# A change to a kernel

A Trainium2 kernel in raw Bass. Each change is traced through the code before it is run; then its result is given, and at the end why.

## The inputs

From the reference program:

~~~python
D_MODEL = 1024
BATCH = 1
SEQ = 512
DEPTH = 1
MIX_WIDTH = D_MODEL
ATT_WIDTH = MIX_WIDTH // 2
GMLP_WIDTH = MIX_WIDTH - ATT_WIDTH
ATT_HEAD_DIM = 64
N_ATT_HEADS = ATT_WIDTH // ATT_HEAD_DIM
N_GMLP_GROUPS = 8
GMLP_GROUP_DIM = GMLP_WIDTH // N_GMLP_GROUPS
CHUNK = 128
Q_BLOCK = 128
D_FF = 2816
CONV_WIDTH = 3
EPS = 1e-6
Q_END = ATT_WIDTH
K_END = 2 * ATT_WIDTH
V_END = 3 * ATT_WIDTH
U_END = V_END + GMLP_WIDTH
G_END = U_END + GMLP_WIDTH
IN_COLS = G_END + N_ATT_HEADS
CHUNK_2 = 64
LEFT_CHUNKS = 8
BAND = (LEFT_CHUNKS + 1) * CHUNK_2
MLA_HEADS = 8
MLA_Q_RANK = 256
MLA_KV_RANK = 128
MLA_NOPE = 64
MLA_ROPE = 32
MLA_QK = MLA_NOPE + MLA_ROPE
MLA_V = 64
ROPE_THETA = 10000.0
CA_HEADS = 8
CA_HEAD_DIM = 64
REL_CLIP = 128
D_MIX = MLA_HEADS * MLA_V + CA_HEADS * CA_HEAD_DIM
D_IN = MLA_Q_RANK + MLA_KV_RANK + MLA_ROPE + 3 * CA_HEADS * CA_HEAD_DIM
N_MOD = 6
NEG_INF = -1e30
_drawn_inputs = setup_inputs
def setup_inputs(seed=0):
    out = dict(first_inputs(seed))
    for name, value in second_inputs(seed + 1).items():
        if name != "x":
            out[name + "_2"] = value
    return out
def setup_inputs(seed=0):
    import zlib
    import numpy as np
    out = dict(_drawn_inputs(seed))
    spreads = {}
    factors = {'norm_mix_g': 3.442,
     'gmlp_norm_g': 8.0,
     'norm_ffn_g': 4.451,
     'conv_b': 8.0,
     'g_attn_norm_2': 6.946,
     'g_q_latent_2': 8.0,
     'g_kv_latent_2': 5.34,
     'g_mla_q_2': 8.0,
     'g_mla_k_2': 8.0,
     'g_ca_q_2': 8.0,
     'g_ca_k_2': 8.0,
     'conv_b_2': 17.98,
     'g_mlp_norm_2': 6.337}
    for name, (base, spread) in spreads.items():
        noise = np.random.default_rng([zlib.crc32(name.encode()), seed]).standard_normal(out[name].shape)
        drawn = base * np.exp(spread * noise) if base else spread * noise
        out[name] = __import__('jax').numpy.asarray(drawn.astype(out[name].dtype))
    for name, factor in factors.items():
        out[name] = (out[name] * factor).astype(out[name].dtype)
    return out
~~~

## The kernel

This version passes the check below. Parts that the changes do not touch are left out, as marked.

~~~python
from contextlib import ExitStack
import numpy as np
import concourse.bass as bass
from concourse import mybir
ALU = mybir.AluOpType
ACT = mybir.ActivationFunctionType
F32 = mybir.dt.float32
F32R = mybir.dt.float32r
BF16 = mybir.dt.bfloat16
I32 = mybir.dt.int32
AX_X = mybir.AxisListType.X
P = 128
D = 1024
T = 512
KD = D // P
TB = T // P
HEADS = 8
HD = 64
PAIRS = HEADS // 2
# ... lines 20 to 23 left out
MLA_QK = 96
# ... lines 25 to 28 left out
CHUNK = 2048
# ... lines 30 to 36 left out
H = T // 2
# ... lines 38 to 44 left out
BASE1 = {}
BASE2 = {}
at = 0
for name, count in STREAM1:
    BASE1[name] = at
# ... lines 50 to 53 left out
    BASE2[name] = at
# ... lines 55 to 67 left out
def build(nc, xT, cols_in, stream1, down1, stream2, down2, ada, c_row, w_spatial_T, b_spatial_rows, positions, rel_rows, outT):
    ctx = ExitStack()
    with ctx:
        def sem(name):
# ... lines 72 to 78 stand in the diff
            return slice(H * j, H * j + H)
# ... lines 80 to 103 left out
        def col(name, j=0):
            return cols[:, bass.ds(COLS[name][0] + j, 1)]
# ... lines 106 to 111 left out
        with ExitStack() as s:
            v1 = sb("v1", [P, TB, 512], F32, s)
            u_sb = sb("u_sb", [P, 4, T], F32, s)
            q1 = sb("q1", [P, PAIRS, T], F32, s)
# ... lines 116 to 125 stand in the diff
            bsp = sb("bsp", [P, 4, P], F32, s)
            vsum = sb("vsum", [P, TB * HEADS], F32, s)
            vrs = sb("vrs", [P, TB * HEADS], F32, s)
            neg_max1 = sb("neg_max1", [P, 32], F32, s)
            row_sum1 = sb("row_sum1", [P, 32], F32, s)
            ident1 = sb("ident1", [P, P], F32, s)
# ... lines 132 to 138 left out
        with ExitStack() as s:
            qlh = sb("qlh", [P, 2, T], F32R, s)
            qll = sb("qll", [P, 2, T], F32R, s)
            kvh = sb("kvh", [P, T], F32R, s)
# ... lines 143 to 150 stand in the diff
            ident_b2 = sb("ident_b2", [P, P], BF16, s)
            flip = sb("flip", [P, P], F32, s)
            flip_r = sb("flip_r", [P, P], F32R, s)
            ones96 = sb("ones96", [P, P], F32, s)
# ... lines 155 to 157 left out
            sq2 = [sb(f"sq2{b}", [P, T], F32, s) for b in range(2)]
            sqk = [sb(f"sqk{b}", [P, T], F32, s) for b in range(2)]
            with ExitStack() as s2:
# ... lines 161 to 168 stand in the diff
        landed = [sem(f"landed{s}") for s in range(2)]
        hi_done = sem("hi_done")
        hi_first, lo_first = sem("hi_first"), sem("lo_first")
        lo_done = sem("lo_done")
# ... lines 173 to 175 left out
        rel_landed = [sem(f"rel_landed{b}") for b in range(2)]
        rel_high, rel_low = sem("rel_high"), sem("rel_low")
        out_done = sem("out_done")
        setup1, setup2 = sem("setup1"), sem("setup2")
        c_landed, csil_done, csil_moved = sem("c_landed"), sem("csil_done"), sem("csil_moved")
# ... lines 181 to 190 left out
            s.mm, s.h = sems(name, "mm", "h")
# ... lines 192 to 195 left out
            s.mm, s.base, s.tap, s.conv, s.silu, s.gated, s.hi, s.lo = sems(name, "mm", "base", "tap", "conv", "silu", "gated", "hi", "lo")
# ... lines 197 to 201 left out
        p1 = Stage()
        p1.mm, p1.act, p1.dve = sems("p1", "mm", "act", "dve")
        p2 = Stage()
        p2.mm, p2.dve = sems("p2", "mm", "dve")
        forget = Stage()
        forget.act, forget.dve = sems("forget", "act", "dve")
        decay = Stage()
        decay.hi, decay.dve, decay.head = sems("decay", "hi", "dve", "head")
        gate = Stage()
        gate.sq, gate.sum, gate.rstd, gate.done = sems("gate", "sq", "sum", "rstd", "done")
        mixing = Stage()
        mixing.mm, mixing.bias, mixing.done = sems("mixing", "mm", "bias", "done")
        att = Stage()
        att.qk, att.max, att.exp, att.rinv, att.norm, att.pt, att.ptc, att.pv = sems("att", "qk", "max", "exp", "rinv", "norm", "pt", "ptc", "pv")
        heads = Stage()
        heads.hi, heads.lo = sems("heads", "hi", "lo")
        mix = Stage()
        mix.hi, mix.lo = sems("mix", "hi", "lo")
        trig = Stage()
        trig.dve, trig.act, trig.row = sems("trig", "dve", "act", "row")
# ... lines 222 to 224 left out
        head = Stage()
        head.sq, head.ss, head.root, head.rstd, head.pre, head.done = sems("head", "sq", "ss", "root", "rstd", "pre", "done")
        lat = Stage()
        lat.hi, lat.lo = sems("lat", "hi", "lo")
        P1 = {"u": [1, 2, 8, 9], "vg0": 3, "vg": [4, 5, 6, 7], "f": 10, "v0": 11, "v": [12, 13, 14, 15],
              "q": [16, 18, 20, 22], "k": [17, 19, 21, 23]}
# ... lines 231 to 236 stand in the diff
        def job_m(hd, which):
            return 2 + 2 * PAIRS + 2 * hd + which
        N_SQ = {}
        for x in range(2 + 2 * PAIRS + 2 * HEADS):
            N_SQ[x] = x + 1 + (x >= JOB_QL)
# ... lines 242 to 264 stand in the diff
            k = (None, 4, 0)[a] + p
            return xh[:, k, :], xl[:, k, :]
        CSIL_HALVES = [ss_final, bank[7]]
        c_raw = k1[:, 0:D // T, :].rearrange("p k t -> p (k t)")
        q1_room = [q1[:, b, 0:H] for b in range(4)]
        def norm_tile(x):
# ... lines 271 to 278 stand in the diff
            def chunk(source, j, n, slot, width, first=False):
                if not first:
                    sp.wait_ge(lo_done, n - 1)
                sp.dma_start(raw[slot][:, 0:width], source[bass.ds(j * P, P), :]).then_inc(landed[slot], 16)
# ... lines 283 to 324 left out
        def _(pool):
# ... lines 326 to 381 left out
            constant(pool.memset(chunk_b[0:64, 64:P], MASKED))
# ... lines 383 to 395 stand in the diff
            lows(base + 4, BASE2["mkv"])
            for hd in range(2, HEADS):
# ... lines 398 to 401 left out
        def _(act):
# ... lines 403 to 414 left out
            def split_quarter(n, x, used, value):
                m, w = n + 2, CHUNK // 4
                if x == 0:
                    act.wait_ge(used, value)
                    act.wait_ge(landed[m % 2], 16 * (m // 2 + 1))
                ins = act.activation(wh[m % 2][:, w * x:w * x + w], raw[m % 2][:, w * x:w * x + w], ACT.Copy)
                if x == 3:
                    ins.then_inc(hi_done, 1)
# ... lines 423 to 435 left out
            def norm_high(norm, eps, shift=None, aside=()):
                for x in range(2 * KD):
# ... lines 438 to 443 left out
                    if shift is None:
                        act.activation(xh[:, k, half(j)], norm_tile(x), ACT.Copy).then_inc(norm.hi, 1)
# ... lines 446 to 475 stand in the diff
                square(norm, m, res.h, WHOLE + x + 1, WHOLE + x + 1, half(j))
# ... lines 477 to 568 left out
            act.activation(dec_q[:, :], dec_all[:, :], ACT.Copy).then_inc(decay.hi, 1)
            split_next(5, p1.mm, P1["v0"])
            split_next(6, p1.mm, P1["v"][3])
            def queries(p):
                act.wait_ge(p1.mm, P1["q"][p])
                act.activation(q1[:, p, :], (bank[0] if p == 0 else NEXT_BANK)[:, :], ACT.Copy, scale=HD ** -0.5).then_inc(p1.act, 1)
# ... lines 575 to 591 stand in the diff
            def sines():
# ... lines 593 to 595 left out
                act.activation(q_trig[64:96, :], turn[64:96, :], ACT.Sin, bias=halfpi_c[64:96, :], scale=-1.0).then_inc(trig.act, 1)
                act.activation(k_trig[0:64, :], turn[0:64, :], ACT.Sin, bias=halfpi_c[0:64, :], scale=-1.0).then_inc(trig.act, 1)
# ... lines 598 to 603 left out
            def load_rel(hd):
                if hd >= 2:
                    act.wait_ge(rel_low, hd - 1)
                src = bass.AP(rel_rows.tensor, hd * REL_LEN, [[1, P], [1, T - 64]])
                act.dma_start(rel[hd % 2][:, 0:T - 64], src).then_inc(rel_landed[hd % 2], 16)
                src = bass.AP(rel_rows.tensor, hd * REL_LEN + T - 64, [[1, 64], [1, 64]])
                act.dma_start(rel[hd % 2][0:64, T - 64:T], src).then_inc(rel_landed[hd % 2], 16)
# ... lines 611 to 648 left out
            for p in range(PAIRS + 1):
# ... lines 650 to 656 left out
                if p:
                    for which in range(2):
                        x = job_c(p - 1, which)
# ... lines 660 to 669 stand in the diff
                        x = job_m(hd, which)
                        act.wait_ge(head.ss, x - 3 if hd else x - which)
                        if which == 0:
                            head_square(sq2[hd % 2][:, :], bank[m_bank(hd)][:, :], P2["mq"][hd])
                        else:
                            head_square(sqk[hd % 2][0:64, :], bank[m_bank(hd) + 1][0:64, :], P2["mk"][hd])
                if hd:
# ... lines 677 to 686 stand in the diff
            residual_down(res_down2, None, BASE2["down"])
        @block.vector
        def _(dve):
# ... lines 690 to 739 left out
            def residual_out(res, norm, gain, ada_too):
                zero(norm, ss_acc)
# ... lines 742 to 747 stand in the diff
                    piece(res, norm, gain, x)
# ... lines 749 to 775 left out
            def up(L, ada_too):
# ... lines 777 to 807 left out
                four_tiles(KF // 2 - 1, 1 if ada_too else 0)
            def heads_low(a, p):
                high, low = head_tiles(a, p)
# ... lines 811 to 834 stand in the diff
                    dve.wait_ge(mix.hi, e0 + e + 1)
                    dve.tensor_tensor(xl[:, tile0 + e, :], source(e)[:, :], xh[:, tile0 + e, :].bitcast(F32), ALU.subtract).then_inc(mix.lo, 1)
# ... lines 837 to 883 left out
            for t in range(4):
# ... lines 885 to 887 left out
                dve.wait_ge(mixing.bias, t + 1)
                dve.tensor_tensor(scratch[t][:, :], scratch[t][:, :], u_sb[:, t, :], ALU.mult).then_inc(mixing.done, 1)
            def keys(p):
                dve.wait_ge(p1.mm, P1["k"][p])
                dve.tensor_copy(k1[:, p, :], (bank[1] if p == 0 else NEXT_BANK)[:, :]).then_inc(p1.dve, 1)
# ... lines 893 to 912 stand in the diff
            residual_out(res_out1, norm_ffn, None, True)
            norm_tiles(norm_ffn, lambda k: col("ffn_g", k), None, lambda: piece(res_out1, norm_ffn, None, 3))
# ... lines 915 to 977 left out
            for p in range(PAIRS):
                for which, (out, g) in enumerate(((cq, "cq_g"), (ck, "ck_g"))):
                    r = head_rstd(job_c(p, which))
                    dve.scalar_tensor_tensor(out[:, p, :], bank[c_bank(p) + which][:, :], col(g), r[:, :], ALU.mult, ALU.mult).then_inc(head.done, 1)
            for t in range(TB):
                dve.wait_ge(p2.mm, P2["v"][t])
                dve.tensor_copy(v2[:, t, :], V2_BANKS[t][:, :]).then_inc(p2.dve, 1)
# ... lines 985 to 991 stand in the diff
                        mla_values(t)
                tile = bank[m_bank(hd)]
                r = head_rstd(job_m(hd, 0))
                dve.tensor_tensor(mq[:, hd, :], tile[:, :], q_trig, ALU.mult).then_inc(head.pre, 1)
                dve.wait_ge(head.pre, 4 + 2 * hd)
                dve.tensor_tensor(mq[:, hd, :], mq[:, hd, :], r[:, :], ALU.mult).then_inc(head.done, 1)
                tile = bank[m_bank(hd) + 1]
# ... lines 999 to 1005 stand in the diff
# ... lines 1006 to 1008 left out
        def _(pe):
            def split_product(out, lhs, rhs, first, last):
                for n, (a, b) in enumerate(((0, 0), (0, 1), (1, 0))):
                    ins = pe.matmul(out, lhs[a], rhs[b], start=first and n == 0, stop=last and n == 2)
                return ins
            def weights(slot, a, b):
                return wh[slot][:, a:b], wl[slot][:, a:b]
# ... lines 1016 to 1033 left out
            def tokens_tiles(banks, order, slots, n0, mm, ready=None):
                for c in range(2):
                    pe.wait_ge(lo_done, n0 + c + 1)
                    for t in order:
                        if c == 0 and ready is not None:
                            ready(t)
                        for kk in range(4):
                            k = 4 * c + kk
                            ins = split_product(banks[t][:, :], inputs(k, P * t, P * t + P), weights(slots[c], 512 * kk, 512 * kk + 512),
                                                k == 0, k == KD - 1)
                        if c == 1 or t == order[-1]:
                            ins.then_inc(mm, 1)
# ... lines 1046 to 1080 stand in the diff
                high, low = head_tiles(a, k)
                return high[:, t0:t1], low[:, t0:t1]
            def first_out(base, a, k):
                for e in range(2):
                    c = PAIR_COLS * k + P * e
# ... lines 1086 to 1102 stand in the diff
                    ins = first_out(base, a, k)
                    if k == PAIRS - 1:
                        ins.then_inc(res.mm, 2)
                def inputs(k, t0, t1):
                    return mixed(a, k, t0, t1)
                for m in range(2, WHOLE):
                    n = base + m // 2
# ... lines 1110 to 1116 stand in the diff
                for x, (m, j, b) in enumerate(PIECES):
# ... lines 1118 to 1204 left out
            for t in range(4):
                for c in range(TB):
                    for g in (2 * t, 2 * t + 1):
                        a = HD * (g % 2)
                        ins = pe.matmul(MIX_BANKS[t][a:a + HD, P * c:P * c + P], vg[:, c, HD * g:HD * g + HD], wsT[:, g, :], start=True, stop=True)
                ins.then_inc(mixing.mm, 1)
            n = BASE1["qk"]
            pe.wait_ge(lo_done, n + 1)
# ... lines 1213 to 1253 stand in the diff
            base = N1 + N_DOWN
            def head_sum(job, out, ones_of, squares):
                pe.wait_ge(head.sq, N_SQ[job])
                for n, sq in enumerate(squares):
                    ins = pe.matmul(out[:, :], ones_of[:, :], sq[:, :], start=n == 0, stop=n == len(squares) - 1)
                ins.then_inc(head.ss, 1)
# ... lines 1260 to 1295 left out
            def pairs_taken(t):
                if t == 2:
                    pair_sums(PAIRS - 1)
# ... lines 1299 to 1359 stand in the diff
def pair_chunks(w):
# ... lines 1361 to 1374 left out
def kernel(**inputs):
# ... lines 1376 to 1381 left out
    for quadrant in range(4):
        wf[:, 32 * quadrant:32 * quadrant + HEADS] = w[:, 2560:2568]
    qk = np.concatenate([np.concatenate([w[:, P * p:P * p + P], w[:, 512 + P * p:512 + P * p + P]], 1) for p in range(PAIRS)], 1)
# ... lines 1385 to 1396 left out
    mkv = pad_columns(np.concatenate([wk, wkv[:, :, HD:].reshape(P, 512)], 1), CHUNK)
# ... lines 1398 to 1425 left out
    for quadrant in range(4):
# ... lines 1427 to 1433 left out
    scale = f32(MLA_QK ** -0.5)
# ... lines 1435 to 1438 left out
    arrays = {
# ... lines 1440 to 1447 left out
        "w_spatial_T": f["w_spatial"][0].transpose(2, 0, 1).reshape(P, HEADS * P),
        "b_spatial_rows": np.repeat(f["b_spatial"][0].reshape(4, 2, 1, P), HD, axis=2).transpose(1, 2, 0, 3).reshape(P, 4 * P),
# ... lines 1450 to 1456 stand in the diff
        args[name] = nc.dram_tensor(name, a.shape, mybir.dt.from_np(a.dtype), kind="ExternalInput").ap()
# ... lines 1458 to 1461 left out
~~~

## The check

Each version is built for the chip and then run in the instruction-level simulator with its race detector on. The run must end, and the outputs must be finite and agree with the reference within bounds. A version can fail by a data race, a semaphore race, a deadlock, NaN or inf, wrong values, a read of memory that it has not written, or a refusal by the build. The simulator fills memory that was never written with NaN and refuses most reads of bytes that still belong to an earlier tile.

## Change 1, to the kernel above

~~~diff
--- before.py
+++ after.py
@@ -72,7 +72,8 @@
             return ctx.enter_context(nc.semaphore(name))
         def sb(name, shape, dt=F32, scope=ctx):
             return scope.enter_context(nc.sbuf_tensor(name, shape, dt))
-        bank = [ctx.enter_context(nc.psum_tensor(f"bank{b}", [P, 512], F32)) for b in range(8)]
+        psum = ctx.enter_context(nc.psum_tensor("psum", [P, 8, 512], F32))
+        bank = [psum[:, b, :] for b in range(8)]
         SS_BANKS = bank[2:4]
         SS_FINAL = bank[6]
         def half(j):
@@ -116,10 +117,10 @@
             k1 = sb("k1", [P, PAIRS, T], F32, s)
             dec_q = sb("dec_q", [P, T], F32R, s)
             dec_all = sb("dec_all", [P, T], F32, s)
-            dec_k = [sb(f"dec_k{b}", [P, T], F32R, s) for b in range(2)]
+            dec_k = [sb(f"dec_k{b}", [P, T], F32R, s) for b in range(4)]
             lf = [sb(f"lf{b}", [P, T], F32, s) for b in range(2)]
-            prob1 = [sb(f"prob1{b}", [P, T], F32, s) for b in range(4)]
-            probT1 = [sb(f"probT1{b}", [P, T], F32, s) for b in range(2)]
+            prob1 = [sb(f"prob1{b}", [P, 2, T], F32, s) for b in range(3)]
+            probT1 = [sb(f"probT1{b}", [P, 2, T], F32, s) for b in range(2)]
             oh = sb("oh", [P, PAIRS, T], F32R, s)
             csil = sb("csil", [P, D], F32, s)
             wsT = sb("wsT", [P, HEADS, P], F32, s)
@@ -143,8 +144,8 @@
             kvl = sb("kvl", [P, T], F32R, s)
             k_rope = sb("k_rope", [P, T], F32, s)
             v2 = sb("v2", [P, TB, 512], F32, s)
-            prob2 = [sb(f"prob2{b}", [P, T], F32, s) for b in range(4)]
-            probT2 = [sb(f"probT2{b}", [P, T], F32, s) for b in range(2)]
+            prob2 = [sb(f"prob2{b}", [P, 2, T], F32, s) for b in range(3)]
+            probT2 = [sb(f"probT2{b}", [P, 2, T], F32, s) for b in range(2)]
             neg_max2 = sb("neg_max2", [P, 64], F32, s)
             row_sum2 = sb("row_sum2", [P, 64], F32, s)
             ident2 = sb("ident2", [P, P], F32, s)
@@ -161,8 +162,8 @@
                 cq = sb("cq", [P, PAIRS, T], F32, s2)
                 ck = sb("ck", [P, PAIRS, T], F32, s2)
                 rel = [sb(f"rel{b}", [P, T], F32, s2) for b in range(2)]
-                rel_h = [sb(f"rel_h{b}", [P, T], F32R, s2) for b in range(2)]
-                rel_l = [sb(f"rel_l{b}", [P, T], F32R, s2) for b in range(2)]
+                rel_h = [sb(f"rel_h{b}", [P, T], F32R, s2) for b in range(4)]
+                rel_l = [sb(f"rel_l{b}", [P, T], F32R, s2) for b in range(4)]
             with ExitStack() as s2:
                 mq = sb("mq", [P, HEADS, T], F32, s2)
                 mk = sb("mk", [P, HEADS, T], F32, s2)
@@ -231,6 +232,7 @@
         P2 = {"kv": 1, "rope": 2, "ql": [3, 4], "q": [5, 7, 9, 11], "k": [6, 8, 10, 12], "v0": 13, "v": [14, 15, 16, 17],
               "mq": [18 + 2 * x for x in range(HEADS)], "mk": [19 + 2 * x for x in range(HEADS)], "mv": [34, 35, 36, 37]}
         V2_BANKS = bank[4:6] + bank[0:2]
+        MV_BANKS = bank[4:6] + bank[2:4]
         JOB_KV, JOB_QL = 0, 1
         def job_c(p, which):
             return 2 + 2 * p + which
@@ -242,23 +244,28 @@
         def c_bank(p):
             return (6, 4, 0)[p % 3]
         def m_bank(hd):
-            return 2 * (hd % 3)
-        UNITS = HEADS * TB
-        PAIR_UNITS = 2 * TB
-        Q_STEPS = TB
-        NORM_LAG = 2
+            return (2, 0, 4)[hd % 3]
+        STEPS = PAIRS * TB
+        NORM_LAG = 1
+        TURN_LAG = 2
         LAG = 3
-        S_BANKS = [[bank[0], bank[2], bank[1]], [bank[2], bank[7], bank[0], bank[1]], [bank[0], bank[1], bank[7], bank[2]]]
-        NEXT_BANK = bank[7]
-        HEADS_BANKS = bank[5:7]
+        NEXT_BANK = bank[3]
+        TURN_BANKS = psum[:, 4:6, :]
+        HEADS_BANKS = bank[6:8]
         MIX_BANKS = [bank[4], bank[7], bank[5], bank[6]]
-        FIRST_OUT = bank[0:2]
+        FIRST_OUT = bank[2:4]
         OUT_BANKS = bank[3:7]
         PIECES = [(KD - 2, 0, OUT_BANKS[2]), (KD - 1, 0, OUT_BANKS[3]), (KD - 2, 1, OUT_BANKS[0]), (KD - 1, 1, OUT_BANKS[1])]
         WHOLE = KD - 2
         DOWN_PIECES = [bank[5], bank[7]]
-        def unit(a, u):
-            return a * UNITS + u
+        def unit(a, step):
+            return a * STEPS + step
+        def width(step):
+            return P * (step % TB + 1)
+        def scores_banks(a, V):
+            if a == 0:
+                return [bank[(2 * V + e) % 3] for e in range(2)]
+            return [bank[b] for b in ((2, 3), (0, 1))[V % 2]]
         def head_tiles(a, p):
             if a == 0:
                 return oh[:, p, :], ol[:, p, :]
@@ -271,8 +278,6 @@
             return scratch[2 + x % 2][:, half(x // 2 % 2)]
         def sq_room(n):
             return scratch[n // 2 % 2][:, half(n % 2)] if n < KD else q1_room[n % 4]
-        def scores_bank(a, U):
-            return S_BANKS[a][U % len(S_BANKS[a])]
         block = ctx.enter_context(nc.Block())
         @block.sync
         def _(sp):
@@ -383,13 +388,13 @@
             for t in rel:
                 constant(pool.memset(t[64:P, T - 64:T], MASKED))
             def rel_parts(hd):
-                b = hd % 2
-                pool.wait_ge(rel_landed[b], 32 * (hd // 2 + 1))
-                if hd >= 2:
-                    pool.wait_ge(att.qk, unit(1, TB * (hd - 1)))
-                pool.tensor_copy(rel_h[b][:, :], rel[b][:, :]).then_inc(rel_high, 1)
+                source, high, low = rel[hd % 2], rel_h[hd % 4], rel_l[hd % 4]
+                pool.wait_ge(rel_landed[hd % 2], 32 * (hd // 2 + 1))
+                if hd >= 4:
+                    pool.wait_ge(att.qk, 2 * unit(1, TB * (hd // 2 - 1)))
+                pool.tensor_copy(high[:, :], source[:, :]).then_inc(rel_high, 1)
                 pool.wait_ge(rel_high, hd + 1)
-                pool.tensor_tensor(rel_l[b][:, :], rel[b][:, :], rel_h[b][:, :].bitcast(F32), ALU.subtract).then_inc(rel_low, 1)
+                pool.tensor_tensor(low[:, :], source[:, :], high[:, :].bitcast(F32), ALU.subtract).then_inc(rel_low, 1)
             lows(base + 2, base + 4)
             rel_parts(0)
             rel_parts(1)
@@ -446,30 +451,29 @@
                     else:
                         act.activation(xh[:, k, half(j)], norm_tile(x), ACT.Identity, bias=mod[:, shift, k:k + 1]).then_inc(norm.hi, 1)
             def heads_high(a, p):
-                act.wait_ge(att.pv, unit(a, PAIR_UNITS * (p + 1)))
+                act.wait_ge(att.pv, unit(a, TB * (p + 1)))
                 act.activation(head_tiles(a, p)[0], HEADS_BANKS[p % 2][:, :], ACT.Copy).then_inc(heads.hi, 1)
-            def attend(a, prob, probT, neg_max, row_sum, col0, after=None, beside=None):
-                for step in range(UNITS + LAG):
+            def attend(a, prob, probT, neg_max, row_sum, col0, beside=None):
+                for step in range(STEPS + LAG):
                     if beside is not None:
                         beside(step)
-                    if step >= LAG:
-                        U, w = unit(a, step - LAG), P * ((step - LAG) % TB + 1)
-                        act.wait_ge(att.pt, U + 1)
-                        if U >= 2:
-                            act.wait_ge(att.pv, U - 1)
-                        act.activation(probT[U % 2][:, 0:w], bank[3 + U % 2][:, 0:w], ACT.Copy).then_inc(att.ptc, 1)
-                    if step < UNITS:
-                        U, w = unit(a, step), P * (step % TB + 1)
-                        c = col0 + step
-                        act.wait_ge(att.max, U + 1)
-                        if U >= 4:
-                            act.wait_ge(att.pt, U - 3)
-                        act.activation(prob[U % 4][:, 0:w], scores_bank(a, U)[:, 0:w], ACT.Exp, bias=neg_max[:, c:c + 1],
-                                       scale=1.0, accum_out=row_sum[:, c:c + 1]).then_inc(att.exp, 1)
-                        if after is not None and step % TB == TB - 1:
-                            after(step // TB)
-                    if step > PAIR_UNITS + LAG and (step - LAG - 1) % PAIR_UNITS == 0:
-                        heads_high(a, (step - LAG - 1) // PAIR_UNITS - 1)
+                    if TURN_LAG <= step < STEPS + TURN_LAG:
+                        V, w = unit(a, step - TURN_LAG), width(step - TURN_LAG)
+                        act.wait_ge(att.pt, V + 1)
+                        if V >= 2:
+                            act.wait_ge(att.pv, V - 1)
+                        act.activation(probT[V % 2][:, :, 0:w], TURN_BANKS[:, :, 0:w], ACT.Copy).then_inc(att.ptc, 1)
+                    if step < STEPS:
+                        V, w = unit(a, step), width(step)
+                        if V >= 3:
+                            act.wait_ge(att.pt, V - 2)
+                        for e in range(2):
+                            c = col0 + 2 * step + e
+                            act.wait_ge(att.max, 2 * V + e + 1)
+                            act.activation(prob[V % 3][:, e, 0:w], scores_banks(a, V)[e][:, 0:w], ACT.Exp, bias=neg_max[:, c:c + 1],
+                                           scale=1.0, accum_out=row_sum[:, c:c + 1]).then_inc(att.exp, 1)
+                    if step > TB + LAG - 1 and (step - LAG) % TB == 0:
+                        heads_high(a, (step - LAG) // TB - 1)
                 heads_high(a, PAIRS - 1)
             def piece(res, norm, x):
                 m, j, _ = PIECES[x]
@@ -575,17 +579,17 @@
             queries(0)
             split_next(7, p1.mm, P1["k"][0])
             def beside(step):
-                p = step // PAIR_UNITS + 1
-                if p < PAIRS and step % PAIR_UNITS == Q_STEPS:
+                p, x = step // TB + 1, step % TB
+                if p < PAIRS and x == 1:
                     queries(p)
-                if p < PAIRS and step % PAIR_UNITS == PAIR_UNITS - 1:
+                if p < PAIRS and x == 3:
                     split_next(7 + p, p1.mm, P1["k"][p])
-                t = step - PAIR_UNITS * (PAIRS - 1)
+                t = step - (STEPS - TB - 1)
                 if 0 <= t < 4:
                     act.wait_ge(p1.mm, P1["k"][PAIRS - 1])
                     act.wait_ge(mixing.done, t + 1)
                     act.activation(xh[:, 4 + t, :], scratch[t][:, :], ACT.Copy).then_inc(mix.hi, 1)
-            attend(0, prob1, probT1, neg_max1, row_sum1, 0, None, beside)
+            attend(0, prob1, probT1, neg_max1, row_sum1, 0, beside)
             residual_out(res_out1, norm_ffn, BASE1["out"])
             norm_high(norm_ffn, eps_c, None, after_out(res_out1, norm_ffn, BASE1["out"]))
             up(up1, BASE1["up"])
@@ -660,10 +664,15 @@
                         head_root(x, HD, SS_BANKS[which], 1 if which else 8)
             split_next(base + 6, p2.mm, P2["v0"])
             load_rel(2)
+            load_rel(3)
             def next_chunk(step):
-                if TB <= step < TB + 4:
-                    split_quarter(base + 7, step - TB, p2.mm, P2["v"][TB - 1])
-            attend(1, prob2, probT2, neg_max2, row_sum2, 0, lambda hd: load_rel(hd + 3) if hd + 3 < HEADS else None, next_chunk)
+                if 2 <= step < 6:
+                    split_quarter(base + 7, step - 2, p2.mm, P2["v"][TB - 1])
+                p, x = step // TB, step % TB
+                if x == 3 and p < 2:
+                    load_rel(2 * p + 4)
+                    load_rel(2 * p + 5)
+            attend(1, prob2, probT2, neg_max2, row_sum2, 0, next_chunk)
             for hd in range(HEADS + 1):
                 if hd < HEADS:
                     for which in range(2):
@@ -677,10 +686,10 @@
                     for which in range(2):
                         head_root(job_m(hd - 1, which), MLA_QK, bank[6 + which])
             def next_chunks(step):
-                if TB <= step < TB + 8:
-                    n, x = (step - TB) // 4, (step - TB) % 4
+                if 2 <= step < 10:
+                    n, x = (step - 2) // 4, (step - 2) % 4
                     split_quarter(base + 8 + n, x, p2.mm, (P2["mq"][HEADS - 1], P2["mv"][TB - 1])[n])
-            attend(2, prob2, probT2, neg_max2, row_sum2, UNITS, None, next_chunks)
+            attend(2, prob2, probT2, neg_max2, row_sum2, 2 * STEPS, next_chunks)
             residual_out(res_out2, norm_mlp2, BASE2["out"])
             norm_high(norm_mlp2, eps_c, 3, after_out(res_out2, norm_mlp2, BASE2["out"]))
             up(up2, BASE2["up"])
@@ -742,6 +751,9 @@
                 for m in range(WHOLE):
                     if ada_too and m in (0, 2):
                         ada_sum(m // 2 + 1)
+                    if ada_too and m == 4:
+                        for e in range(2):
+                            dve.tensor_copy(CSIL_HALVES[e][:, :], csil[:, T * e:T * e + T]).then_inc(csil_moved, 1)
                     add_residual(res, m, (FIRST_OUT[m] if m < 2 else OUT_BANKS[m % 4]), m + 1, gain)
                     add_square(norm, ss_acc, m)
                 for x in range(len(PIECES) - 1):
@@ -811,24 +823,31 @@
                 dve.wait_ge(heads.hi, PAIRS * a + p + 1)
                 dve.tensor_tensor(low, HEADS_BANKS[p % 2][:, :], high.bitcast(F32), ALU.subtract).then_inc(heads.lo, 1)
             def attend(a, prob, neg_max, row_sum, col0, before=None, beside=None):
-                for step in range(UNITS + NORM_LAG):
-                    if step >= NORM_LAG:
-                        u = step - NORM_LAG
-                        U, w, c = unit(a, u), P * (u % TB + 1), col0 + u
-                        dve.wait_ge(att.exp, U + 1)
-                        dve.reciprocal(row_sum[:, c:c + 1], row_sum[:, c:c + 1]).then_inc(att.rinv, 1)
-                        dve.wait_ge(att.rinv, U + 1)
-                        dve.tensor_scalar(prob[U % 4][:, 0:w], prob[U % 4][:, 0:w], row_sum[:, c:c + 1], None, ALU.mult).then_inc(att.norm, 1)
-                    if step < UNITS:
+                for step in range(STEPS + NORM_LAG):
+                    if step < STEPS:
                         if before is not None:
                             before(step)
-                        U, w, c = unit(a, step), P * (step % TB + 1), col0 + step
-                        dve.wait_ge(att.qk, U + 1)
-                        dve.tensor_reduce(neg_max[:, c:c + 1], scores_bank(a, U)[:, 0:w], AX_X, ALU.max, negate=True).then_inc(att.max, 1)
+                        V, w, c = unit(a, step), width(step), col0 + 2 * step
+                        if a == 0:
+                            for e in range(2):
+                                dve.wait_ge(att.qk, 2 * V + e + 1)
+                                dve.tensor_reduce(neg_max[:, c + e:c + e + 1], scores_banks(a, V)[e][:, 0:w], AX_X, ALU.max, negate=True).then_inc(att.max, 1)
+                        else:
+                            b = (2, 0)[V % 2]
+                            dve.wait_ge(att.qk, 2 * V + 2)
+                            dve.tensor_reduce(neg_max[:, c:c + 2], psum[:, b:b + 2, 0:w], AX_X, ALU.max, negate=True).then_inc(att.max, 2)
                         if beside is not None:
                             beside(step)
-                    if step > PAIR_UNITS + LAG + 1 and (step - LAG - 2) % PAIR_UNITS == 0:
-                        heads_low(a, (step - LAG - 2) // PAIR_UNITS - 1)
+                    if step >= NORM_LAG:
+                        v = step - NORM_LAG
+                        V, w, c = unit(a, v), width(v), col0 + 2 * v
+                        dve.wait_ge(att.exp, 2 * V + 2)
+                        dve.reciprocal(row_sum[:, c:c + 2], row_sum[:, c:c + 2]).then_inc(att.rinv, 1)
+                        dve.wait_ge(att.rinv, V + 1)
+                        dve.tensor_scalar(prob[V % 3][:, 0, 0:w], prob[V % 3][:, 0, 0:w], row_sum[:, c:c + 1], None, ALU.mult).then_inc(att.norm, 1)
+                        dve.tensor_scalar(prob[V % 3][:, 1, 0:w], prob[V % 3][:, 1, 0:w], row_sum[:, c + 1:c + 2], None, ALU.mult).then_inc(att.norm, 1)
+                    if step > TB + LAG and (step - LAG - 1) % TB == 0:
+                        heads_low(a, (step - LAG - 1) // TB - 1)
                 heads_low(a, PAIRS - 1)
             def mix_low(e0, count, tile0, source):
                 for e in range(count):
@@ -893,20 +912,17 @@
             keys(0)
             def decay_head(hd):
                 if hd < HEADS:
-                    dve.tensor_scalar(dec_k[hd % 2][:, :], dec_all[:, :], col("head_row", hd), None, ALU.mult).then_inc(decay.head, 1)
+                    dve.tensor_scalar(dec_k[hd % 4][:, :], dec_all[:, :], col("head_row", hd), None, ALU.mult).then_inc(decay.head, 1)
             decay_head(0)
             decay_head(1)
             def next_keys(step):
-                p = step // PAIR_UNITS + 1
-                if p < PAIRS and step % PAIR_UNITS == PAIR_UNITS - 1:
+                p = step // TB + 1
+                if p < PAIRS and step % TB == 3:
                     keys(p)
             def beside(step):
-                if step % TB == TB - 1:
-                    decay_head(step // TB + 2)
-                if step in (UNITS - 2, UNITS - 1):
-                    e = step - (UNITS - 2)
-                    dve.tensor_copy(CSIL_HALVES[e][:, :], csil[:, T * e:T * e + T]).then_inc(csil_moved, 1)
-                t = step - PAIR_UNITS * (PAIRS - 1) - 1
+                if step % TB < 2:
+                    decay_head(2 * (step // TB) + 2 + step % TB)
+                t = step - (STEPS - TB)
                 if 0 <= t < 4:
                     mix_low(t, 1, 4 + t, lambda e: scratch[t])
             attend(0, prob1, neg_max1, row_sum1, 0, next_keys, beside)
@@ -985,7 +1001,7 @@
             attend(1, prob2, neg_max2, row_sum2, 0)
             def mla_values(t):
                 dve.wait_ge(p2.mm, P2["mv"][t])
-                dve.tensor_copy(v2[:, t, :], V2_BANKS[t][:, :]).then_inc(p2.dve, 1)
+                dve.tensor_copy(v2[:, t, :], MV_BANKS[t][:, :]).then_inc(p2.dve, 1)
             for hd in range(HEADS):
                 if hd == HEADS - 1:
                     for t in range(TB):
@@ -999,7 +1015,7 @@
                 r = head_rstd(job_m(hd, 1))
                 dve.scalar_tensor_tensor(mk[0:64, hd, :], tile[0:64, :], col_at("mk_g", 0, 64), r[0:64, :], ALU.mult, ALU.mult).then_inc(head.pre, 1)
                 dve.tensor_tensor(mk[64:P, hd, :], k_rope[64:P, :], r[64:P, :], ALU.mult).then_inc(head.done, 1)
-            attend(2, prob2, neg_max2, row_sum2, UNITS)
+            attend(2, prob2, neg_max2, row_sum2, 2 * STEPS)
             dve.wait_ge(norm_final.tmp, KD)
             residual_out(res_out2, norm_mlp2, 2, False)
             norm_tiles(norm_mlp2, lambda k: modA[:, 1, k:k + 1], lambda k: mod[:, 3, k:k + 1], lambda: piece(res_out2, norm_mlp2, 2, 3))
@@ -1046,35 +1062,42 @@
             def norm_sum(norm, j, acc, count):
                 pe.wait_ge(acc, count)
                 pe.matmul(SS_BANKS[j][:, half(j)], ones[:, :], ss_acc[:, half(j)], start=True, stop=True).then_inc(norm.ss, 1)
-            def attend(a, scores, v, prob, probT, ident, beside=None):
-                for step in range(UNITS + LAG + 1):
-                    if step < UNITS:
-                        U, hd, i = unit(a, step), step // TB, step % TB
-                        n = len(S_BANKS[a])
-                        if U >= n:
-                            pe.wait_ge(att.exp, U - n + 1)
-                        scores(hd, i, scores_bank(a, U), P * (i + 1)).then_inc(att.qk, 1)
-                    if LAG <= step < UNITS + LAG:
-                        U, i = unit(a, step - LAG), (step - LAG) % TB
-                        pe.wait_ge(att.norm, U + 1)
-                        if U >= 2:
-                            pe.wait_ge(att.ptc, U - 1)
-                        for j in range(i + 1):
-                            ins = pe.transpose(bank[3 + U % 2][:, P * j:P * j + P], prob[U % 4][:, P * j:P * j + P], ident[:, :])
+            def attend(a, ready, scores, bias, v, prob, probT, ident, beside=None):
+                for step in range(STEPS + LAG):
+                    if step < STEPS:
+                        V, p, i, w = unit(a, step), step // TB, step % TB, width(step)
+                        outs = scores_banks(a, V)
+                        ready(step)
+                        for e in range(2):
+                            if a == 0 and V >= 2:
+                                pe.wait_ge(att.exp, 2 * V + e - 2)
+                            elif a > 0 and step >= 2:
+                                pe.wait_ge(att.exp, 2 * V - 2)
+                            scores(p, i, e, outs[e], w)
+                        for e in range(2):
+                            bias(p, i, e, outs[e], w).then_inc(att.qk, 1)
+                    if beside is not None:
+                        beside(step)
+                    if TURN_LAG <= step < STEPS + TURN_LAG:
+                        V, i = unit(a, step - TURN_LAG), (step - TURN_LAG) % TB
+                        pe.wait_ge(att.norm, 2 * V + 2)
+                        if V >= 1:
+                            pe.wait_ge(att.ptc, V)
+                        for e in range(2):
+                            for j in range(i + 1):
+                                ins = pe.transpose(TURN_BANKS[:, e, P * j:P * j + P], prob[V % 3][:, e, P * j:P * j + P], ident[:, :])
                         ins.then_inc(att.pt, 1)
-                    if step > LAG:
-                        u = step - LAG - 1
-                        U, hd, i = unit(a, u), u // TB, u % TB
-                        pe.wait_ge(att.ptc, U + 1)
-                        p, r = hd // 2, HD * (hd % 2)
-                        if p >= 2 and u % PAIR_UNITS == 0:
+                    if step >= LAG:
+                        V, p, i = unit(a, step - LAG), (step - LAG) // TB, (step - LAG) % TB
+                        pe.wait_ge(att.ptc, V + 1)
+                        if p >= 2 and i == 0:
                             pe.wait_ge(heads.lo, PAIRS * a + p - 1)
                         for j in range(i + 1):
-                            ins = pe.matmul(HEADS_BANKS[p % 2][r:r + HD, P * i:P * i + P], v[:, j, HD * hd:HD * hd + HD],
-                                            probT[U % 2][:, P * j:P * j + P], start=j == 0, stop=j == i)
+                            for e in range(2):
+                                r, c = HD * e, HD * (2 * p + e)
+                                ins = pe.matmul(HEADS_BANKS[p % 2][r:r + HD, P * i:P * i + P], v[:, j, c:c + HD],
+                                                probT[V % 2][:, e, P * j:P * j + P], start=j == 0, stop=j == i)
                         ins.then_inc(att.pv, 1)
-                    if beside is not None:
-                        beside(step)
             def mixed(a, k, t0=0, t1=T):
                 if k >= PAIRS:
                     return inputs(k, t0, t1)
@@ -1086,17 +1109,17 @@
                     ins = split_product(FIRST_OUT[e][:, :], weights(base % 2, c, c + P), mixed(a, k), k == PAIRS, k == PAIRS - 1)
                 return ins
             def out_begins(base, a, step):
-                k = PAIRS + step - UNITS
-                if step < UNITS or k >= KD:
+                if step < STEPS:
                     return
-                if k == PAIRS:
+                if step == STEPS:
                     pe.wait_ge(lo_done, base + 1)
                     if a == 0:
                         pe.wait_ge(mix.lo, 4)
                     else:
                         pe.wait_ge(heads.lo, PAIRS * a)
-                    pe.wait_ge(att.exp, unit(a, UNITS - 1))
-                first_out(base, a, k)
+                    pe.wait_ge(att.exp, 2 * unit(a, STEPS - 1))
+                for k in ((4, 5), (6,), (7,))[step - STEPS]:
+                    first_out(base, a, k)
             def residual_out(res, norm, base, a):
                 for k in range(PAIRS):
                     pe.wait_ge(heads.lo, PAIRS * a + k + 1)
@@ -1110,7 +1133,7 @@
                     if m % 2 == 0:
                         pe.wait_ge(lo_done, n + 1)
                     if m >= 4:
-                        pe.wait_ge(res.h, m - 3)
+                        pe.wait_ge(res.h, m - 2)
                     features_tile(OUT_BANKS[m % 4], n % 2, m % 2, inputs=inputs).then_inc(res.mm, 1)
                 n = base + WHOLE // 2
                 pe.wait_ge(lo_done, n + 1)
@@ -1213,41 +1236,42 @@
             for e in range(2):
                 pe.wait_ge(p1.dve, e + 1)
                 features_tile(bank[e], n % 2, e).then_inc(p1.mm, 1)
-            def next_pair(step):
-                out_begins(BASE1["out"], 0, step)
-                p, x = step // PAIR_UNITS + 1, step % PAIR_UNITS
-                e = 0 if x < Q_STEPS else 1
-                share = (2, 3)[e]
-                first = (x - e * Q_STEPS) * share
-                if p >= PAIRS or first >= KD:
+            def next_pair(quarter):
+                p, e, k0 = quarter // 4 + 1, quarter % 4 // 2, 4 * (quarter % 2)
+                if p >= PAIRS:
                     return
                 n = BASE1["qk"] + p
-                if x == 0:
+                if k0 == 0 and e == 0:
                     pe.wait_ge(lo_done, n + 1)
-                    if p == 1:
-                        pe.wait_ge(mixing.done, 2)
-                    else:
-                        pe.wait_ge(p1.dve, TB + p)
-                elif x == Q_STEPS:
+                    pe.wait_ge(p1.dve, TB + p)
+                elif k0 == 0:
                     pe.wait_ge(p1.act, 9 + p)
-                for k in range(first, min(first + share, KD)):
+                for k in range(k0, k0 + 4):
                     a = PAIR_COLS * k + P * e
                     ins = split_product(NEXT_BANK[:, :], weights(n % 2, a, a + P), inputs(k), k == 0, k == KD - 1)
                     if k == KD - 1:
                         ins.then_inc(p1.mm, 1)
-            def rows(hd):
-                return slice(HD * (hd % 2), HD * (hd % 2) + HD)
-            def forgetting(hd, i, out, w):
-                r = rows(hd)
-                if hd % 2 == 0 and i == 0:
-                    pe.wait_ge(p1.act, 9 + hd // 2)
-                    pe.wait_ge(p1.dve, TB + 1 + hd // 2)
-                pe.matmul(out[:, 0:w], q1[r, hd // 2, P * i:P * i + P], k1[r, hd // 2, 0:w], start=True, stop=False)
-                pe.wait_ge(decay.head, hd + 1)
-                pe.matmul(out[:, 0:w], dec_q[:, P * i:P * i + P], dec_k[hd % 2][:, 0:w], start=False, stop=False)
+            def rows(e):
+                return slice(HD * e, HD * e + HD)
+            def forgetting_ready(step):
+                if step % TB == 0:
+                    p = step // TB
+                    pe.wait_ge(p1.act, 9 + p)
+                    pe.wait_ge(p1.dve, TB + 1 + p)
+            def forgetting(p, i, e, out, w):
+                pe.matmul(out[:, 0:w], q1[rows(e), p, P * i:P * i + P], k1[rows(e), p, 0:w], start=True, stop=False)
+            def decays(p, i, e, out, w):
+                hd = 2 * p + e
+                if i == 0:
+                    pe.wait_ge(decay.head, hd + 1)
+                pe.matmul(out[:, 0:w], dec_q[:, P * i:P * i + P], dec_k[hd % 4][:, 0:w], start=False, stop=False)
                 return pe.matmul(out[:, w - P:w], ident_b1[:, :], causal_b[:, :], start=False, stop=True)
+            def beside(step):
+                next_pair(step + 1)
+                out_begins(BASE1["out"], 0, step)
+            next_pair(0)
             pe.wait_ge(mixing.done, 4)
-            attend(0, forgetting, v1, prob1, probT1, ident1, next_pair)
+            attend(0, forgetting_ready, forgetting, decays, v1, prob1, probT1, ident1, beside)
             residual_out(res_out1, norm_ffn, BASE1["out"], 0)
             up(up1, norm_ffn, BASE1["up"])
             residual_down(up1, res_down1, BASE1["down"], norm_attn2)
@@ -1299,61 +1323,69 @@
                 pe.wait_ge(head.done, 3 + t)
             n = BASE2["cv"]
             tokens_tiles(V2_BANKS, range(TB), (n % 2, (n + 1) % 2), n, p2.mm, pairs_taken)
-            def chunked(hd, i, out, w):
-                r = rows(hd)
-                if hd == 0 and i == 0:
-                    pe.wait_ge(head.root, job_c(PAIRS - 1, 0) + 1)
-                if hd == 0 and i == 1:
+            def chunked_ready(step):
+                if step == 0:
+                    pe.wait_ge(head.root, job_c(PAIRS - 1, 1) + 1)
+                if step == 1:
                     pe.wait_ge(head.done, 2 * PAIRS)
-                if hd == 0 and i >= 2:
-                    pe.wait_ge(p2.dve, i + 1)
-                pe.matmul(out[:, 0:w], cq[r, hd // 2, P * i:P * i + P], ck[r, hd // 2, 0:w], start=True, stop=False)
+                    pe.wait_ge(p2.dve, TB)
+            def chunked(p, i, e, out, w):
+                pe.matmul(out[:, 0:w], cq[rows(e), p, P * i:P * i + P], ck[rows(e), p, 0:w], start=True, stop=False)
+            def relative(p, i, e, out, w):
+                hd = 2 * p + e
                 if i == 0:
                     pe.wait_ge(rel_low, hd + 1)
-                pe.matmul(out[:, 0:w], flip_r[:, :], rel_h[hd % 2][:, T - w:T], start=False, stop=False)
-                return pe.matmul(out[:, 0:w], flip_r[:, :], rel_l[hd % 2][:, T - w:T], start=False, stop=True)
-            attend(1, chunked, v2, prob2, probT2, ident2)
-            n = BASE2["mkv"]
-            pe.wait_ge(lo_done, n + 1)
+                pe.matmul(out[:, 0:w], flip_r[:, :], rel_h[hd % 4][:, T - w:T], start=False, stop=False)
+                return pe.matmul(out[:, 0:w], flip_r[:, :], rel_l[hd % 4][:, T - w:T], start=False, stop=True)
+            nq, nk = BASE2["mq"], BASE2["mkv"]
+            def mla_head(hd):
+                if hd == 0:
+                    pe.wait_ge(lo_done, nk + 1)
+                    pe.wait_ge(att.exp, 2 * unit(1, STEPS - 1))
+                if hd == 1:
+                    pe.wait_ge(att.exp, 2 * unit(1, STEPS))
+                if hd >= 3:
+                    pe.wait_ge(head.done, 2 * PAIRS + 2 * (hd - 2))
+                for k in range(2):
+                    a = 1024 * k + P * hd
+                    ins = split_product(bank[m_bank(hd)][:, :], weights(nq % 2, a, a + P), (qlh[:, k, :], qll[:, k, :]), k == 0, k == 1)
+                ins.then_inc(p2.mm, 1)
+                split_product(bank[m_bank(hd) + 1][:, :], weights(nk % 2, P * hd, P * hd + P), (kvh[:, :], kvl[:, :]), True, True).then_inc(p2.mm, 1)
+            def first_heads(step):
+                if step in (STEPS, STEPS + 1):
+                    mla_head(step - STEPS)
+            attend(1, chunked_ready, chunked, relative, v2, prob2, probT2, ident2, first_heads)
             def mla_values(t):
                 pe.wait_ge(head.done, 2 * PAIRS + 2 * (6 + t // 2))
-                split_product(V2_BANKS[t][:, :], (kvh[:, P * t:P * t + P], kvl[:, P * t:P * t + P]), weights(n % 2, 1024, 1536),
+                split_product(MV_BANKS[t][:, :], (kvh[:, P * t:P * t + P], kvl[:, P * t:P * t + P]), weights(nk % 2, 1024, 1536),
                               True, True).then_inc(p2.mm, 1)
-            nq = BASE2["mq"]
-            for hd in range(HEADS + 1):
-                if hd < HEADS:
-                    if hd == 0:
-                        pe.wait_ge(att.exp, unit(1, UNITS))
-                    if hd >= 3:
-                        pe.wait_ge(head.done, 2 * PAIRS + 2 * (hd - 2))
-                    for k in range(2):
-                        a = 1024 * k + P * hd
-                        ins = split_product(bank[m_bank(hd)][:, :], weights(nq % 2, a, a + P), (qlh[:, k, :], qll[:, k, :]), k == 0, k == 1)
-                    ins.then_inc(p2.mm, 1)
-                    split_product(bank[m_bank(hd) + 1][:, :], weights(n % 2, P * hd, P * hd + P), (kvh[:, :], kvl[:, :]), True, True).then_inc(p2.mm, 1)
+            for hd in range(1, HEADS + 1):
+                if 2 <= hd < HEADS:
+                    mla_head(hd)
                 if hd == HEADS:
                     mla_values(0)
                     mla_values(1)
-                if hd:
-                    for which in range(2):
-                        x = job_m(hd - 1, which)
-                        if hd == 1:
-                            pe.wait_ge(heads.lo, 2 * PAIRS)
-                        if hd >= 2:
-                            pe.wait_ge(head.root, x - 1)
-                        head_sum(x, bank[6 + which], ones96, [(sq2, sqk)[which][(hd - 1) % 2]])
+                for which in range(2):
+                    x = job_m(hd - 1, which)
+                    if hd == 1:
+                        pe.wait_ge(heads.lo, 2 * PAIRS)
+                    if hd >= 2:
+                        pe.wait_ge(head.root, x - 1)
+                    head_sum(x, bank[6 + which], ones96, [(sq2, sqk)[which][(hd - 1) % 2]])
             mla_values(2)
             mla_values(3)
-            def latent(hd, i, out, w):
-                if hd == 0 and i < 2:
-                    pe.wait_ge(p2.dve, TB + i + 3)
-                if hd == 0 and i == 2:
+            def latent_ready(step):
+                if step == 0:
+                    pe.wait_ge(p2.dve, 2 * TB)
+                if step == 1:
+                    pe.wait_ge(head.done, 2 * PAIRS + 2 * HEADS)
                     pe.wait_ge(head.root, job_m(HEADS - 1, 1) + 1)
-                if hd == 0 and i == 3:
-                    pe.wait_ge(head.done, 2 * PAIRS + 2 * HEADS)
+            def latent(p, i, e, out, w):
+                hd = 2 * p + e
                 pe.matmul(out[:, 0:w], mq[:, hd, P * i:P * i + P], mk[:, hd, 0:w], start=True, stop=False)
+            def chunk_mask(p, i, e, out, w):
                 return pe.matmul(out[:, w - P:w], ident_b2[:, :], chunk_b[:, :], start=False, stop=True)
-            attend(2, latent, v2, prob2, probT2, ident2, lambda step: out_begins(BASE2["out"], 2, step))
+            attend(2, latent_ready, latent, chunk_mask, v2, prob2, probT2, ident2, lambda step: out_begins(BASE2["out"], 2, step))
             residual_out(res_out2, norm_mlp2, BASE2["out"], 2)
             up(up2, norm_mlp2, BASE2["up"])
             residual_down(up2, res_down2, BASE2["down"], None)
@@ -1450,7 +1482,7 @@
         "positions": f["positions_2"].reshape(1, T).astype(np.int32),
         "rel_rows": f["rel_bias_2"][0][:, distance + REL_CLIP],
     }
-    nc = bacc.Bacc("TRN2", target_bir_lowering=False, num_devices=1, dynamic_dma_scratch_size=8192)
+    nc = bacc.Bacc("TRN2", target_bir_lowering=False, num_devices=1, dynamic_dma_scratch_size=4096)
     args = {}
     for name, a in arrays.items():
         a = arrays[name] = np.ascontiguousarray(a)
~~~

### Trace

1. Hunks, in order.
- PSUM becomes one tensor `psum [P, 8, 512]`, with `bank[b]` a slice of it.
- `dec_k` goes from 2 to 4 buffers. `prob1` and `prob2` become 3 tiles of `[P, 2, T]`. `probT1` and `probT2` become 2 tiles of `[P, 2, T]`. `rel_h` and `rel_l` go from 2 to 4.
- `MV_BANKS`, `m_bank`, `STEPS` = 16, `NORM_LAG` 1, `TURN_LAG` 2, `LAG` 3, `NEXT_BANK` = 3, `TURN_BANKS` = 4 and 5, `HEADS_BANKS` = 6 and 7, `FIRST_OUT` = 2 and 3. `scores_banks` replaces `scores_bank`.
- Pool: `rel_parts` indexes modulo 4 and waits `att.qk` in pair units.
- ACT: `attend`, `heads_high`, `beside`, `next_chunk(s)` and `load_rel` move to pair steps.
- DVE: `attend` takes pairs and `att.max`, `att.norm` count heads. The csil copies move into `residual_out`. `decay_head`, `next_keys` and `mla_values` shift.
- PE: `attend` is split into scores and bias. `out_begins`, `res.h`, `next_pair`, `mla_head` and the ready functions change.
- The DMA scratch falls from 8192 to 4096.

2. Operands and space. The ACT copy `probT[V % 2][:, :, 0:w], TURN_BANKS[:, :, 0:w]` reads two PSUM banks in one instruction; the Trainium skill states that trn2 allows this. The DVE reduce over `psum[:, b:b + 2, 0:w]` has one PSUM input and a `[P, 2]` output. Each matmul and each transpose still lands in a single bank. SBUF growth per partition in the first scope is 4 KiB (`dec_k`) + 4 (`prob1`, 8 to 12) + 4 (`probT1`, 4 to 8) = 12 KiB. In the second scope it is 4 + 4 + 8 = 16 KiB where the rel tiles live. The remaining allocations are left out, so no total can be formed and this stays open.

3. PE scores at a=0, first trips. Banks are `bank[(2 * V + e) % 3]`. With n = 2V+e:
- V=0: n=0 in bank 0, n=1 in bank 1.
- V=1: n=2 in bank 2, n=3 in bank 0.
- V=2: n=4 in bank 1, n=5 in bank 2.

A bank taken by n was last used by n-3, so the write needs `att.exp` >= n-2 = 2V+e-2. The code waits exactly that amount, but under `if a == 0 and V >= 2`. At V=2 the waits are 2 and 3, which is right. At V=15 they are 28 and 29, also right.
At V=1, e=0 the need is 0. At V=1, e=1 the need is `att.exp` >= 1, and no wait is issued. Does something else order that write to bank 0?

4. All PE waits between the step 0 scores and the write at V=1, e=1:
- Step 0 `decays`: `decay.head` >= 1 and >= 2. These come from `decay_head(0)` and `decay_head(1)`, which DVE runs before its `attend`, so before any `att.max`.
- `beside(0)` calls `next_pair(1)`: p=1, e=0, k0=4. Both wait branches require `k0 == 0`, so there is no wait.
- `out_begins(..., 0)` returns, since 0 < `STEPS`.
- Turning needs step >= 2 and the value product needs step >= 3, so neither runs.
- `forgetting_ready(1)`: 1 % 4 is not 0, so there is no wait.
- Step 1 scores e=0 write bank 2, with no wait.
- Step 1 scores e=1 write bank 0 with `start=True`, with no wait.

The waits before `attend` (`mixing.done`, `p1.act`, `p1.dve`) are all met by work earlier than the step 0 maximum.

5. The readers of bank 0 at V=0. DVE runs `tensor_reduce(neg_max..., scores_banks(a, V)[0][:, 0:w])` after `att.qk` >= 1. ACT then runs `Exp` from the same bank after `att.max` >= 1. Both are ordered after the PE writes of V=0, and nothing orders them before the PE write of V=1, e=1. That write covers columns 0 to 255 of partitions 0 to 127, and the readers cover columns 0 to 127, so the bytes overlap. The twelve matmuls of `next_pair(1)` in between give time but no order. The Trainium skill says that a TensorE write beside a VectorE or ScalarE read in one bank and quadrant collides and is not arbitrated. This is an unordered read and write on PSUM.

6. Attention a=1 and a=2. The banks are (2, 3) for even V and (0, 1) for odd. The wait `att.exp` >= 2V-2 from step 2 means that all heads through V-2 are done, the last users of those banks. This closes. Steps 0 and 1 rely on the ready waits: `head.root` at step 0, `head.done` with `p2.dve` >= `TB` at step 1 for a=1.

7. Deadlock at a=0. PE step 2 turns V=0 after `att.norm` >= 2. DVE reaches that in its step 1, after the maxima of V=1, whose `att.qk` PE gave in its step 1. ACT step 2 copies the turn after `att.pt` >= 1 and then does the exponentials of V=2. PE step 3 waits `att.exp` >= 4 and 5, and those precede nothing circular. The queries handoff: ACT step 1 waits `P1["q"][1]`, given by PE at its step 0, and PE `next_pair(2)` then waits `p1.act` >= 10. No cycle appears.

8. Turn and probability buffers. PE overwrites banks 4 and 5 after `att.ptc` >= V. ACT overwrites `prob[V % 3]` after `att.pt` >= V-2, so V-3 has been turned. `probT[V % 2]` waits `att.pv` >= V-1, so V-2 has been consumed. `dec_k[hd % 4]`: at step 4p+x DVE writes head 2p+2+x before the norm work; for p=1, heads 4 and 5 replace 0 and 1 after `att.qk` of V=4, and in PE program order that follows V=3's use. All of these hold.

9. Output start. `out_begins` at step 16 waits `att.exp` >= 2·unit(a, 15), so V of step 14 is done. At a=0 step 15 holds banks 0 and 1, and at a=2 V=47 also holds (0, 1). `FIRST_OUT` 2 and 3 are therefore free. `res.h` >= m-2 at m=4 gives 2, the second row of `FIRST_OUT`, which sat in bank 3; this agrees.

10. Weighing. The missing wait at V=1, e=1 exists on every schedule, since no semaphore links the V=0 readers of bank 0 to that write, and a race detector does not depend on the timing that may hide it. Space could refuse the build earlier, but the printed lines do not show that. Wrong values would only follow from the same race. The forecast is a data race on PSUM bank 0 between PE at step 1 of the first attention and the step 0 maximum and exponential.

Verdict before the run: it fails with a data race (chance of passing: 5 in 100).

### Result

The version failed with a data race.

~~~text
PsumBankConflict: PSUM bank conflict (core 0): PE WRITE(psum) and the earlier PE WRITE(psum) both use PSUM bank 0, partitions 0-31, and nothing orders them: the earlier instruction is PE instruction #455 and engine PE is only synchronized with PE instructions through #442. PSUM collision: two Tensor Engine matmuls from different row tiles (stationary operands at SBUF partitions 0 and 64, tiling mode 64x128) write the same PSUM bank quadrant (partitions 0-127 and 0-127) without ordering. The PE array runs different row tiles of one tiling mode concurrently; on trn2 this is NRT error 1004 (PSUM_COLLISION) at 4 or more fp32 columns per matmul and silently wrong sums at 1-2 columns.
Prior Instruction I-3917 :  PE Matmult wait:S[p1_dve]>=5 out=[dt.float32@psum_set:[[4096, 128], [1, 128]]] in=[dt.float32@k1_set:[[2048, 64], [1, 128]], dt.float32@q1_set:[[2048, 64], [1, 128]]] start_tensor_calc=True stop_tensor_calc=False tile_size=(64, 128) tile_position=(0, 0) 
Current Instruction I-3938 :  PE Matmult out=[dt.float32@psum_set:[[4096, 128], [1, 256]]] in=[dt.float32@k1_set+131072:[[2048, 64], [1, 256]], dt.float32@q1_set+131200:[[2048, 64], [1, 128]]] start_tensor_calc=True stop_tensor_calc=False tile_size=(64, 128) tile_position=(64, 0) 
~~~

## Trying a fix

Steps 3 to 5 found the missing wait. I-3917 is V=0, e=0; I-3938 is V=1, e=1, the other row tile, so queue order is not enough. A repair must supply `att.exp` >= 1 here; from V=2, and at a=1 and a=2, the printed waits cover reuse.

~~~diff
--- before.py
+++ after.py
@@ -1070,5 +1070,5 @@
                         ready(step)
                         for e in range(2):
-                            if a == 0 and V >= 2:
+                            if a == 0 and 2 * V + e >= 3:
                                 pe.wait_ge(att.exp, 2 * V + e - 2)
                             elif a > 0 and step >= 2:
~~~

The wait now starts at V=1, e=1 with `att.exp` >= 1. That exponential follows `att.max` 1 and `att.qk` 1, which the last matmul of V=0, e=0 gives, so both the PE write and the two readers are ordered. PE step 0 already issued what they need, so no cycle arises. Later PSUM handoffs, such as the move of csil into bank 7, or left-out users of banks 2 and 3, could still hide a second fault. Chance of passing: 77 in 100.

The patched version passed the check.

The run confirms that the one changed guard removes the conflict, and the check found no second fault; the patched version was not run on a chip. The patch cures the fault. It gives up only the unordered start of the V=1, e=1 score, which has to wait for its bank anyway, and keeps all of the change. The feared handoffs of bank 7, bank 2 and bank 3, partly a guess at left-out lines, raised nothing.

## Why change 1 failed

The message states the deciding rule, and the Trainium skill's page "PSUM — Partial Sum Buffer" agrees: TensorE writes from different row tiles of one tiling mode into one bank and quadrant need ordering by software. Before the change, `if U >= n: pe.wait_ge(att.exp, U - n + 1)` counted in the index by which the banks rotate, so it covered the first reuse.

On a chip 18 matmuls stand between the two writes, so that pair may not overlap (not run). The DVE and ACT reads of bank 0 are equally unordered with the write, and the same page makes that a real hazard.

The trace in hindsight. The forecast of a data race on bank 0 was right. Steps 3 and 4 decided it: the reuse count, and the search that found no wait between.

Step 10 is false in naming the pair: "between PE at step 1 of the first attention and the step 0 maximum and exponential". The reported pair is PE against PE. The trace never considered row tiles, though its reader race is real and the same wait removes it.

Step 2 left space open because allocations were left out; the result shows that the build accepted it. The patched version's pass bears out steps 6 to 9 for the simulator only.

To carry over. When PSUM banks rotate per head rather than per step, compute the first reuse in the rotating index and check that the guard starts there or that another wait covers it; check too whether the two writes come from different row tiles.
